# A change to a kernel

A Trainium2 kernel in Tile. Each change is traced through the code before it is run; then its result is given, and at the end why.

## The inputs

From the reference program:

~~~python
D_MODEL = 1024
BATCH = 1
SEQ = 512
DEPTH = 2
CHUNK = 64
N_MIXERS = 2
N_LAYERS_A = (DEPTH + N_MIXERS - 1) // N_MIXERS
N_LAYERS_B = DEPTH // N_MIXERS
CONV_A_WIDTH = 31
CONV_B_WIDTH = 3
N_GROUPS = 4
EXPERTS_PER_GROUP = 8
N_EXPERTS = N_GROUPS * EXPERTS_PER_GROUP
TOP_K = 2
D_EXPERT = D_MODEL // 2
ROUTE_BLOCK = 128
ALPHA = (2.0 * DEPTH) ** 0.25
BETA = (8.0 * DEPTH) ** -0.25
LN_EPS = 1e-5
kernel_name = "hybrid_conv_hmoe_deepnorm_adaln"
_drawn_inputs = setup_inputs
def setup_inputs(seed: int = 0) -> dict:
    key = jax.random.key(seed)
    ks = jax.random.split(key, 26)
    D, F = D_MODEL, D_EXPERT
    nrm = lambda k, shape, s: jax.random.normal(k, shape, jnp.float32) * s
    return {
        "x": nrm(ks[0], (BATCH, SEQ, D), 1.0),
        "c": nrm(ks[1], (BATCH, D), 1.0),
        "ada_w": nrm(ks[2], (DEPTH, D, 6 * D), 0.5 * D ** -0.5),
        "ada_b": nrm(ks[3], (DEPTH, 6 * D), 0.01),
        "a_w_in": nrm(ks[4], (N_LAYERS_A, D, 2 * D), D ** -0.5),
        "a_b_in": nrm(ks[5], (N_LAYERS_A, 2 * D), 0.01),
        "a_w_dw": nrm(ks[6], (N_LAYERS_A, CONV_A_WIDTH, D), CONV_A_WIDTH ** -0.5),
        "a_b_dw": nrm(ks[7], (N_LAYERS_A, D), 0.01),
        "a_ln_g": 1.0 + nrm(ks[8], (N_LAYERS_A, D), 0.01),
        "a_ln_b": nrm(ks[9], (N_LAYERS_A, D), 0.01),
        "a_w_out": nrm(ks[10], (N_LAYERS_A, D, D), BETA * D ** -0.5),
        "a_b_out": nrm(ks[11], (N_LAYERS_A, D), 0.01),
        "b_w_in": nrm(ks[12], (N_LAYERS_B, D, 3 * D), D ** -0.5),
        "b_w_dw": nrm(ks[13], (N_LAYERS_B, CONV_B_WIDTH, D), CONV_B_WIDTH ** -0.5),
        "b_w_out": nrm(ks[14], (N_LAYERS_B, D, D), BETA * D ** -0.5),
        "mix_ln_g": 1.0 + nrm(ks[15], (DEPTH, D), 0.01),
        "mix_ln_b": nrm(ks[16], (DEPTH, D), 0.01),
        "ffn_ln_g": 1.0 + nrm(ks[17], (DEPTH, D), 0.01),
        "ffn_ln_b": nrm(ks[18], (DEPTH, D), 0.01),
        "r_w_group": nrm(ks[19], (DEPTH, D, N_GROUPS), D ** -0.5),
        "r_b_group": nrm(ks[20], (DEPTH, N_GROUPS), 0.01),
        "r_w_expert": nrm(ks[21], (DEPTH, D, N_EXPERTS), D ** -0.5),
        "r_b_expert": nrm(ks[22], (DEPTH, N_EXPERTS), 0.01),
        "e_w_gate": nrm(ks[23], (DEPTH, N_EXPERTS, D, F), D ** -0.5),
        "e_w_up": nrm(ks[24], (DEPTH, N_EXPERTS, D, F), D ** -0.5),
        "e_w_down": nrm(ks[25], (DEPTH, N_EXPERTS, F, D), BETA * F ** -0.5),
    }
def setup_inputs(seed=0):
    import zlib
    import numpy as np
    out = dict(_drawn_inputs(seed))
    spreads = {}
    factors = {'a_b_in': 7.358,
     'a_b_dw': 4.652,
     'a_ln_g': 5.368,
     'a_ln_b': 7.573,
     'a_b_out': 3.825,
     'mix_ln_b': 2.744,
     'ffn_ln_g': 2.949,
     'ffn_ln_b': 8.099,
     'r_b_group': 4.645,
     'r_b_expert': 6.759}
    for name, (base, spread) in spreads.items():
        noise = np.random.default_rng([zlib.crc32(name.encode()), seed]).standard_normal(out[name].shape)
        drawn = base * np.exp(spread * noise) if base else spread * noise
        out[name] = __import__('jax').numpy.asarray(drawn.astype(out[name].dtype))
    for name, factor in factors.items():
        out[name] = (out[name] * factor).astype(out[name].dtype)
    return out
~~~

## The kernel

This version passes the check below.

~~~python
import math
from collections import deque
from contextlib import ExitStack
import concourse.bass as bass
import concourse.tile as tile
from concourse import mybir
from concourse._compat import with_exitstack
F32 = mybir.dt.float32
F32R = mybir.dt.float32r
BF = mybir.dt.bfloat16
I32 = mybir.dt.int32
AF = mybir.ActivationFunctionType
OP = mybir.AluOpType
AX = mybir.AxisListType
D = 1024
SEQ = 512
KD = 8
NQ = 4
DEPTH = 2
NE = 32
NP = NE // 2
NG = 4
CAP = 64
TAPS = 31
ALPHA = (2.0 * DEPTH) ** 0.25
EPS = 1e-5
RING = 6
NPE = 3
NW2 = 20
BIG = 1e30
FAR = 4096.0
@with_exitstack
def trunk_kernel(ctx: ExitStack, tc: tile.TileContext, x, c, ada_w, ada_b, a_w_in, a_b_in, a_w_dw, a_b_dw,
                 a_ln_g, a_ln_b, a_w_out, a_b_out, b_w_in, b_w_dw, b_w_out, mix_ln_g, mix_ln_b, ffn_ln_g,
                 ffn_ln_b, r_w_group, r_b_group, r_w_expert, r_b_expert, e_w_gate, e_w_up, e_w_down, out,
                 dbg=None, stop=None):
    nc = tc.nc
    sb = ctx.enter_context(tc.tile_pool(name="sb", bufs=1))
    pp = ctx.enter_context(tc.tile_pool(name="pp", bufs=1, space=bass.MemoryType.PSUM))
    ctx.enter_context(tc.manual_schedule())
    V, S, G, PE = nc.vector, nc.scalar, nc.gpsimd, nc.tensor
    def T(shape, dt, tag, bufs=1):
        return sb.tile(shape, dt, name=tag, tag=tag, bufs=bufs)
    def W(shape, dt=F32):
        return sb.tile(shape, dt, name="w2", tag="w2", bufs=NW2)
    def M(shape, dt=F32):
        return sb.tile(shape, dt, name="w4", tag="w4", bufs=4)
    PB = {"a": 4, "b": 2, "c": 2}
    def P(tag, shape=(128, 512)):
        return pp.tile(list(shape), F32, name="p" + tag, tag=tag, bufs=PB[tag])
    def bc(ap, shape):
        return ap.to_broadcast(shape)
    todo, have = deque(), deque()
    state = {"out": 0}
    def pump():
        while todo and state["out"] < RING:
            have.append(todo.popleft()())
            state["out"] += 1
    def unit():
        return have.popleft()
    def done(n=1):
        state["out"] -= n
        pump()
    def R(shape):
        return sb.tile(shape, F32, name="ring", tag="ring", bufs=RING)
    def u_ada(i, r, kp):
        def f():
            t = R([128, 2, 2048])
            nc.sync.dma_start(t, ada_w[i, kp * 256:(kp + 1) * 256, r * 2048:(r + 1) * 2048]
                              .rearrange("(k p) n -> p k n", p=128))
            return t
        return f
    def u_ain(q):
        def f():
            t = R([128, KD, 2, 256])
            for h in range(2):
                nc.sync.dma_start(t[:, :, h, :], a_w_in[0, :, h * D + q * 256:h * D + q * 256 + 256]
                                  .rearrange("(k p) n -> p k n", p=128))
            return t
        return f
    def u_bin(nb):
        def f():
            t = R([128, 3, KD, 128])
            for z, part in enumerate((1, 2, 0)):
                nc.sync.dma_start(t[:, z], b_w_in[0, :, part * D + nb * 128:part * D + nb * 128 + 128]
                                  .rearrange("(k p) n -> p k n", p=128))
            return t
        return f
    def u_out(w, h):
        def f():
            t = R([128, 4, D])
            nc.sync.dma_start(t, w[h * 512:(h + 1) * 512, :].rearrange("(k p) n -> p k n", p=128))
            return t
        return f
    def u_gu(i, g, kp):
        def f():
            t = R([128, 2, 2, 2, 512])
            for s in range(2):
                for z, w in enumerate((e_w_gate, e_w_up)):
                    nc.sync.dma_start(t[:, s, :, z, :], w[i, 2 * g + s, kp * 256:(kp + 1) * 256, :]
                                      .rearrange("(k p) n -> p k n", p=128))
            return t
        return f
    def u_dn(i, g, fp):
        def f():
            t = R([128, 2, 2, D])
            for s in range(2):
                nc.sync.dma_start(t[:, s], e_w_down[i, 2 * g + s, fp * 256:(fp + 1) * 256, :]
                                  .rearrange("(k p) n -> p k n", p=128))
            return t
        return f
    def q_ada(i, r):
        return [u_ada(i, r, kp) for kp in range(4)]
    todo += q_ada(0, 0)
    for q, rnd in enumerate(((0, 1), (0, 2), (1, 0), None)):
        todo.append(u_ain(q))
        if rnd:
            todo += q_ada(*rnd)
    todo += q_ada(1, 1)
    for i in range(DEPTH):
        if i == 1:
            todo += [u_bin(nb) for nb in range(KD)]
        todo += [u_out((a_w_out, b_w_out)[i][0], h) for h in range(2)]
        if i == 0:
            todo += q_ada(1, 2)
        for g in range(NP):
            todo += [u_gu(i, g, kp) for kp in range(4)] + [u_dn(i, g, fp) for fp in range(2)]
    X = T([128, NQ, D], F32, "X")
    nc.sync.dma_start(X, x[0].rearrange("(q p) d -> p q d", p=128))
    pump()
    def half(q, h):
        return X[:, q, h * 512:(h + 1) * 512]
    rows = [W([128, 128]) for _ in range(5)]
    RC = {}
    def prow(t, r, ap):
        n = ap.shape[0]
        S.dma_start(rows[t][r:r + n, :], ap)
        return r + n
    r = prow(0, 0, c.rearrange("o (r p) -> (o r) p", p=128))
    prow(0, r, ada_b.rearrange("l (r p) -> (l r) p", p=128))
    r = 0
    for name, ap in (("b_in", a_b_in), ("b_dw", a_b_dw), ("ln_g", a_ln_g), ("ln_b", a_ln_b), ("b_out", a_b_out),
                     ("mg", mix_ln_g), ("mb", mix_ln_b), ("fg", ffn_ln_g), ("fb", ffn_ln_b)):
        RC[name] = r
        r = prow(1, r, ap.rearrange("l (r p) -> (l r) p", p=128))
    n1 = r
    prow(2, 0, a_w_dw[0, :16].rearrange("k (r p) -> (k r) p", p=128))
    prow(3, 0, a_w_dw[0, 16:].rearrange("k (r p) -> (k r) p", p=128))
    prow(4, 0, b_w_dw[0].rearrange("k (r p) -> (k r) p", p=128))
    def load_router(i):
        t = W([128, KD, NG + NE])
        G.dma_start(t[:, :, :NG], r_w_group[i].rearrange("(k p) n -> p k n", p=128))
        G.dma_start(t[:, :, NG:], r_w_expert[i].rearrange("(k p) n -> p k n", p=128))
        return t
    rb = T([128, DEPTH, NG + NE], F32, "rb")
    for i in range(DEPTH):
        G.dma_start(rb[:, i, :NG], bc(r_b_group[i:i + 1, :], [128, NG]))
        G.dma_start(rb[:, i, NG:], bc(r_b_expert[i:i + 1, :], [128, NE]))
    jp = W([128, 128], I32)
    G.iota(jp, pattern=[[1, 128]], base=0, channel_multiplier=-1)
    ident = T([128, 128], F32, "ident")
    V.tensor_scalar(ident, jp, 0.0, None, op0=OP.is_equal)
    before = T([128, 128], BF, "before")
    V.tensor_scalar(before, jp, 0.0, None, op0=OP.is_gt)
    ones_b = T([128, 128], BF, "ones_b")
    V.memset(ones_b, 1.0)
    mean_w = W([128, 128])
    V.memset(mean_w, 1.0 / D)
    epst = T([128, 1], F32, "epst")
    V.memset(epst, EPS)
    slot = T([128, CAP], F32, "slot")
    G.iota(slot, pattern=[[1, CAP]], base=0, channel_multiplier=0, allow_small_or_imprecise_dtypes=True)
    rev = T([128, NE], F32, "rev")
    G.iota(rev, pattern=[[-1, NE]], base=NE, channel_multiplier=0, allow_small_or_imprecise_dtypes=True)
    lim = T([1, 8], F32, "lim")
    G.iota(lim, pattern=[[CAP, 8]], base=0, channel_multiplier=0, allow_small_or_imprecise_dtypes=True)
    side = T([128, 2], F32, "side")
    V.memset(side, 0.0)
    V.memset(side[:64, 0:1], 1.0)
    V.memset(side[64:, 1:2], 1.0)
    colA = T([128, 104], F32, "colA")
    colP = T([128, n1], F32, "colP")
    dwc = W([128, TAPS * 8])
    dwb = T([128, 24], F32, "dwb")
    for t, n, dst in ((0, 104, colA), (1, n1, colP), (2, 128, dwc[:, :128]), (3, 120, dwc[:, 128:]), (4, 24, dwb)):
        p = P("b")
        PE.transpose(p[:, :n], rows[t][:n, :], ident[:n, :n])
        V.tensor_copy(dst, p[:, :n])
    def pcol(name, j, n=1):
        return colP[:, RC[name] + j:RC[name] + j + n]
    cact = T([128, KD], F32, "cact")
    S.activation(cact, colA[:, :KD], AF.Silu)
    cw = W([128, KD, 32])
    V.tensor_copy(cw, bc(cact[:, :, None], [128, KD, 32]))
    mods = [T([128, 48], F32, f"mods{i}") for i in range(DEPTH)]
    def ada(i, r):
        p = P("b")
        for kp in range(4):
            w = unit()
            for kk in range(2):
                k = kp * 2 + kk
                for j in range(4):
                    PE.matmul(p[32 * j:32 * j + 32, :], cw[:, k, :], w[:, kk, j * 512:(j + 1) * 512],
                              start=k == 0, stop=k == KD - 1)
            done()
        s = W([128, 512])
        S.activation(s, p, AF.Copy)
        q = P("b")
        for b in range(4):
            PE.transpose(q[:, b * 128:(b + 1) * 128], s[:, b * 128:(b + 1) * 128], ident)
        o = r * 16
        V.tensor_add(mods[i][:, o:o + 16].rearrange("p (j b) -> p b j", b=4),
                     q.rearrange("p (b j r) -> p b j r", b=4, r=32)[:, :, :, 0],
                     colA[:, 8 + i * 48 + o:8 + i * 48 + o + 16].rearrange("p (j b) -> p b j", b=4))
        for v in (1, 2, 4, 5):
            if v // 2 == r:
                V.tensor_scalar(mod(i, v), mod(i, v), 1.0, None, op0=OP.add)
    def mod(i, v):
        return mods[i][:, v * 8:v * 8 + 8]
    def affine(g, b, sc, sh):
        a = T([128, KD], F32, "affA", 2)
        o = T([128, KD], F32, "affB", 2)
        V.tensor_mul(a, g, sc)
        V.tensor_mul(o, b, sc)
        V.tensor_add(o, o, sh)
        return a, o
    def row(cols, scale=1.0):
        res = []
        for h in range(2):
            p = P("b")
            for b in range(4):
                PE.transpose(p[:, b * 128:(b + 1) * 128], bc(cols[:, h * 4 + b:h * 4 + b + 1], [128, 128]), ident)
            res.append(W([128, 512]))
            S.activation(res[h], p, AF.Copy, scale=scale)
        return res
    def split(hi, lo, x, E=None):
        S.activation(hi, x, AF.Copy)
        (E or V).tensor_sub(lo, x, hi.bitcast(F32))
    def mm3(p, ah, al, bh, bl, start, stop):
        PE.matmul(p, ah, bh, start=start, stop=False)
        PE.matmul(p, ah, bl, start=False, stop=False)
        PE.matmul(p, al, bh, start=False, stop=stop)
    def ln(q):
        st = T([128, 2, 6], F32, "bst", 2)
        for h in range(2):
            V.bn_stats(st[:, h, :], half(q, h))
        mv = T([128, 4], F32, "mv", 2)
        V.bn_aggr(mv[:, 0:2], st)
        S.activation(mv[:, 2:3], mv[:, 1:2], AF.Sqrt, bias=epst, scale=1.0)
        V.reciprocal(mv[:, 2:3], mv[:, 2:3])
        V.tensor_scalar(mv[:, 3:4], mv[:, 0:1], mv[:, 2:3], -1.0, op0=OP.mult, op1=OP.mult)
        for h in range(2):
            S.activation(half(q, h), half(q, h), AF.Identity, bias=mv[:, 3:4], scale=mv[:, 2:3])
    def to_channels(q, a, o):
        res = []
        for h in range(2):
            p = P("b", (128, 4, 128))
            t = W([128, 4, 128])
            for b in range(4):
                k = h * 4 + b
                PE.transpose(p[:, b, :], X[:, q, k * 128:(k + 1) * 128], ident)
            for b in range(4):
                k = h * 4 + b
                if b % 2:
                    S.activation(t[:, b, :], p[:, b, :], AF.Identity, bias=o[:, k:k + 1], scale=a[:, k:k + 1])
                else:
                    V.tensor_scalar(t[:, b, :], p[:, b, :], a[:, k:k + 1], o[:, k:k + 1], op0=OP.mult, op1=OP.add)
            res.append(t)
        return res
    def scale_rows(q, a, o):
        for h in range(2):
            G.tensor_mul(half(q, h), half(q, h), a[h])
            G.tensor_add(half(q, h), half(q, h), o[h])
    def w_out(uT, grow, pre, after):
        w = [unit(), unit()]
        uh = T([128, KD, SEQ], F32R, "RB")
        ul = T([128, KD, SEQ], F32R, "RC")
        acc = {(q, h): P("bcaa"[q]) for q in range(NQ) for h in range(2)}
        def ready(k):
            pre(k)
            split(uh[:, k, :], ul[:, k, :], uT[k // 2][:, k % 2, :])
            ws = []
            for h in range(2):
                z = w[k // 4][:, k % 4, h * 512:(h + 1) * 512]
                V.tensor_mul(z, z, grow[h])
                ws.append((W([128, 512], F32R), W([128, 512], F32R)))
                split(*ws[h], z)
            if k % 4 == 3:
                done()
            return ws
        def prod(k, q, ws):
            qs = slice(q * 128, (q + 1) * 128)
            for h in range(2):
                mm3(acc[q, h], uh[:, k, qs], ul[:, k, qs], *ws[h], start=k == 0, stop=k == KD - 1)
        for k in range(KD - 2):
            ws = ready(k)
            for q in range(NQ):
                prod(k, q, ws)
        last = [ready(KD - 2), ready(KD - 1)]
        for q in range(NQ):
            for j in range(2):
                prod(KD - 2 + j, q, last[j])
            for h in range(2):
                V.tensor_add(half(q, h), half(q, h), acc[q, h])
            ln(q)
            if q:
                after(q - 1)
        after(NQ - 1)
    xT = [M([128, 2, SEQ]) for _ in range(4)]
    for k in range(KD):
        p = P("a")
        for q in range(NQ):
            PE.transpose(p[:, q * 128:(q + 1) * 128], X[:, q, k * 128:(k + 1) * 128], ident)
        if k % 2:
            S.activation(xT[k // 2][:, k % 2, :], p, AF.Copy)
        else:
            V.tensor_copy(xT[k // 2][:, k % 2, :], p)
    ada(0, 0)
    hT = T([128, KD, SEQ], F32, "RB")
    for k in range(KD):
        V.tensor_scalar(hT[:, k, :], xT[k // 2][:, k % 2, :], mod(0, 1)[:, k:k + 1], mod(0, 0)[:, k:k + 1],
                        op0=OP.mult, op1=OP.add)
    uT = [M([128, 2, SEQ]) for _ in range(4)]
    vt = [uT[k // 2][:, k % 2, :] for k in range(KD)]
    pm = P("c")
    ut = {}
    w = None
    def conv(nb):
        dg = W([128, NPE, 128])
        for j in range(NPE):
            S.activation(dg[:, j, :], ident, AF.Copy, scale=dwc[:, j * 8 + nb:j * 8 + nb + 1])
        p = P("b")
        for j in range(NPE):
            PE.matmul(p, dg[:, j, :], ut[nb][:, j:j + SEQ], start=j == 0, stop=j == NPE - 1)
        S.activation(vt[nb], p, AF.Identity, bias=pcol("b_dw", nb), scale=1.0)
        for j in range(NPE, TAPS):
            V.scalar_tensor_tensor(vt[nb], ut[nb][:, j:j + SEQ], dwc[:, j * 8 + nb:j * 8 + nb + 1], vt[nb],
                                   op0=OP.mult, op1=OP.add)
    def conv_mean(nb):
        PE.matmul(pm, mean_w, vt[nb], start=nb == 0, stop=nb == KD - 1)
    rounds = {1: (0, 1), 3: (0, 2), 5: (1, 0)}
    for nb in range(KD):
        if nb % 2 == 0:
            w = unit()
        s = slice((nb % 2) * 128, (nb % 2) * 128 + 128)
        pg, pa = P("a"), P("a")
        for p, h in ((pg, 1), (pa, 0)):
            for k in range(KD):
                PE.matmul(p, w[:, k, h, s], hT[:, k, :], start=k == 0, stop=k == KD - 1)
        sg = W([128, 512])
        S.activation(sg, pg, AF.Sigmoid, bias=pcol("b_in", 8 + nb), scale=1.0)
        u = ut[nb] = W([128, TAPS - 1 + SEQ])
        G.memset(u[:, :TAPS - 1], 0.0)
        V.scalar_tensor_tensor(u[:, TAPS - 1:], pa, pcol("b_in", nb), sg, op0=OP.add, op1=OP.mult)
        if nb % 2 == 1:
            done()
        if nb in rounds:
            ada(*rounds[nb])
            if nb == 1:
                grow = row(mod(0, 2))
                gb = row(pcol("b_out", 0, 8))
                for h in range(2):
                    G.tensor_mul(gb[h], gb[h], grow[h])
                    for q in range(NQ):
                        G.tensor_scalar(half(q, h), half(q, h), ALPHA, None, op0=OP.mult)
                        G.tensor_add(half(q, h), half(q, h), gb[h])
        conv(nb)
        if nb >= 1:
            conv_mean(nb - 1)
    ada(1, 1)
    conv_mean(KD - 1)
    pv = P("c")
    for k in range(KD):
        V.tensor_sub(vt[k], vt[k], pm)
        sq = W([128, 512])
        S.activation(sq, vt[k], AF.Square)
        PE.matmul(pv, mean_w, sq, start=k == 0, stop=k == KD - 1)
    rs = W([128, 512])
    S.activation(rs, pv, AF.Sqrt, bias=epst, scale=1.0)
    V.reciprocal(rs, rs)
    def conv_norm(k):
        V.tensor_mul(vt[k], vt[k], rs)
        S.activation(vt[k], vt[k], AF.Silu, bias=pcol("ln_b", k), scale=pcol("ln_g", k))
    pre = conv_norm
    for i in range(DEPTH):
        aff, off = affine(pcol("mg", i * 8, 8), pcol("mb", i * 8, 8), mod(i, 4), mod(i, 3))
        rw = load_router(i)
        L = W([128, NQ, NG + NE])
        def after(q):
            hr = to_channels(q, aff, off)
            p = P("c")
            for k in range(KD):
                PE.matmul(p[:, :NG + NE], hr[k // 4][:, k % 4, :], rw[:, k, :], start=k == 0, stop=k == KD - 1)
            V.tensor_add(L[:, q, :], p[:, :NG + NE], rb[:, i, :])
        w_out(uT, grow, pre, after)
        nh = T([128, NQ, D], F32R, "RB")
        nl = T([128, NQ, D], F32R, "RC")
        for q in range(NQ):
            split(nh[:, q, :], nl[:, q, :], X[:, q, :], G)
        if i == 0:
            ada(1, 2)
        arow = row(pcol("mg", i * 8, 8), ALPHA)
        brow = row(pcol("mb", i * 8, 8), ALPHA)
        GF = row(mod(i, 5))
        for q in range(NQ):
            scale_rows(q, arow, brow)
        if dbg is not None and stop == f"mix{i}":
            nc.sync.dma_start(dbg.rearrange("(q p) d -> p q d", p=128), X)
            return
        def t4(n, tag, dt=F32):
            return T([128, NQ, n], dt, "r_" + tag)
        def b4(ap, n):
            return bc(ap[:, :, None], [128, NQ, n])
        Lg, Le = L[:, :, :NG], L[:, :, NG:]
        def first_max(src, n, tag):
            m = T([128, NQ], F32, "r_m" + tag)
            V.tensor_reduce(m, src, axis=AX.X, op=OP.max)
            o = W([128, NQ, n])
            V.tensor_tensor(o, src, b4(m, n), op=OP.is_equal)
            V.tensor_mul(o, o, bc(rev[:, None, NE - n:], [128, NQ, n]))
            k = T([128, NQ], F32, "r_k" + tag)
            V.tensor_reduce(k, o, axis=AX.X, op=OP.max)
            V.tensor_tensor(o, o, b4(k, n), op=OP.is_equal)
            return m, o
        gm, go = first_max(Lg, NG, "g")
        ge = t4(NG, "ge")
        V.tensor_sub(ge, Lg, b4(gm, NG))
        S.activation(ge, ge, AF.Exp)
        V.tensor_scalar(go, go, -1.0, BIG, op0=OP.add, op1=OP.mult)
        for g in range(NG):
            V.tensor_add(Le[:, :, g * 8:g * 8 + 8], Le[:, :, g * 8:g * 8 + 8], b4(go[:, :, g], 8))
        m1, o1 = first_max(Le, NE, "1")
        V.scalar_tensor_tensor(Le, o1, -BIG, Le, op0=OP.mult, op1=OP.add)
        m2, o2 = first_max(Le, NE, "2")
        O = W([128, NQ, NE], BF)
        V.tensor_add(O, o1, o2)
        V.tensor_sub(m2, m2, m1)
        S.activation(m2, m2, AF.Exp)
        pos = P("c", (128, NQ, 128))
        for q in range(NQ):
            for j in range(q):
                PE.matmul(pos[:, q, :NE], ones_b, O[:, j, :], start=j == 0, stop=False)
            PE.matmul(pos[:, q, :NE], before, O[:, q, :], start=q == 0, stop=True)
        cnt = P("c")
        for q in range(NQ):
            PE.matmul(cnt[:, :NE], ones_b, O[:, q, :], start=q == 0, stop=q == NQ - 1)
        Vd = T([128, NQ, NE], F32, "Vd")
        V.scalar_tensor_tensor(Vd, pos[:, :, :NE], FAR, O, op0=OP.add, op1=OP.mult)
        V.tensor_scalar(Vd, Vd, -FAR, None, op0=OP.add)
        gw = T([128, NQ], F32, "r_gw")
        V.tensor_reduce(gw, ge, axis=AX.X, op=OP.add)
        V.reciprocal(gw, gw)
        w1 = T([128, NQ], F32, "r_w1")
        V.tensor_scalar(w1, m2, 1.0, None, op0=OP.add)
        V.reciprocal(w1, w1)
        V.tensor_mul(w1, w1, gw)
        V.tensor_mul(m2, m2, w1)
        Wd = T([128, NQ, NE], F32, "Wd")
        V.tensor_mul(o1, o1, b4(w1, NE))
        V.tensor_mul(o2, o2, b4(m2, NE))
        V.tensor_add(Wd, o1, o2)
        nbf = W([1, NE, 8])
        V.tensor_tensor(nbf, bc(cnt[:1, :NE, None], [1, NE, 8]), bc(lim[:, None, :], [1, NE, 8]), op=OP.is_gt)
        nbs = W([1, NE + NP + 1])
        V.tensor_reduce(nbs[:, :NE], nbf, axis=AX.X, op=OP.add)
        V.tensor_reduce(nbs[:, NE:NE + NP], nbs[:, :NE].rearrange("o (p s) -> o p s", s=2), axis=AX.X, op=OP.max)
        V.tensor_reduce(nbs[:, NE + NP:], nbs[:, :NE], axis=AX.X, op=OP.max)
        nbi = T([1, NE + NP + 1], I32, "nbi")
        V.tensor_copy(nbi, nbs)
        if dbg is not None and stop == f"route{i}":
            nc.sync.dma_start(dbg[:, :128].rearrange("(q p) d -> p q d", p=128)[:, :, :32], Vd)
            nc.sync.dma_start(dbg[:, 128:256].rearrange("(q p) d -> p q d", p=128)[:, :, :32], Wd)
            return
        ov = [W([128, 512]) for _ in range(2)]
        ox = [W([128, 4, 2 * CAP]) for _ in range(2)]
        def blocks(j):
            return nc.values_load(nbi[:1, j:j + 1], min_val=0, max_val=SEQ // CAP)
        def hits(dst, e):
            V.tensor_tensor(dst, bc(slot[:, None, :], [128, dst.shape[1], CAP]),
                            bc(e[:, :, None], [128, dst.shape[1], CAP]), op=OP.is_equal)
        def onehot4(e):
            t = [W([128, 2, 4 * CAP], F32R) for _ in range(2)]
            for j in range(4):
                for h in range(2):
                    hits(t[h][:, :, j * CAP:(j + 1) * CAP], Vd[:, 2 * h:2 * h + 2, e + j])
            return t
        def gather(oh, dst, k0):
            for k2 in (k0, k0 + 2):
                p = P("c", (128, 2, 4 * CAP))
                for k in (k2, k2 + 1):
                    for q in range(NQ):
                        for z, src in enumerate((nh, nl)):
                            PE.matmul(p[:, k - k2], src[:, q, k * 128:(k + 1) * 128], oh[q // 2][:, q % 2, :],
                                      start=q == 0 and z == 0, stop=q == NQ - 1 and z == 1)
                for k in (k2, k2 + 1):
                    S.activation(dst[:, k - k0], p[:, k - k2], AF.Identity, bias=off[:, k:k + 1],
                                 scale=aff[:, k:k + 1])
        def cmat(ohq, C=None):
            p = P("c")
            for q in range(NQ):
                PE.transpose(p[:, q * 128:(q + 1) * 128], ohq(q), ident)
            if C is None:
                C = W([128, 512], F32R)
            S.activation(C, p, AF.Copy)
            return C
        def slot_weights(ohq, e, n):
            p = P("c")
            for q in range(NQ):
                PE.matmul(p[:, :n], ohq(q), Wd[:, q, e:e + n], start=q == 0, stop=q == NQ - 1)
            w = T([128, 3], F32, "ws", 4)
            if n == 1:
                V.tensor_copy(w[:, 2:3], p[:, :1])
            else:
                V.scalar_tensor_tensor(w[:, :2], p[:, :2], 1.0, side, op0=OP.mult, op1=OP.mult, accum_out=w[:, 2:3])
            return w[:, 2:3]
        def split_y(y):
            yh, yl = W([128, 512], F32R), W([128, 512], F32R)
            split(yh, yl, y)
            return yh, yl
        def add_out(q, d, p):
            V.tensor_add(half(q, d), half(q, d), p)
        def block_in(g, base):
            t = W([128, NQ, 2 * CAP], F32R)
            for s in range(2):
                e = T([128, NQ], F32, "eb", 2)
                V.tensor_scalar(e, Vd[:, :, 2 * g + s], -float(base), None, op0=OP.add)
                hits(t[:, :, s * CAP:(s + 1) * CAP], e)
            xt = [W([128, 512]) for _ in range(2)]
            for h in range(2):
                p = P("c")
                for q in range(NQ):
                    for z, src in enumerate((nh, nl)):
                        PE.matmul(p, t[:, q, :], src[:, q, h * 512:(h + 1) * 512], start=q == 0 and z == 0,
                                  stop=q == NQ - 1 and z == 1)
                if h:
                    V.tensor_copy(xt[h], p)
                else:
                    S.activation(xt[h], p, AF.Copy)
            for h in range(2):
                p = P("c", (128, 4, 128))
                for b in range(4):
                    PE.transpose(p[:, b, :], xt[h][:, b * 128:(b + 1) * 128], ident)
                for b in range(4):
                    k = h * 4 + b
                    if b % 2:
                        S.activation(ox[h][:, b], p[:, b, :], AF.Identity, bias=off[:, k:k + 1], scale=aff[:, k:k + 1])
                    else:
                        V.tensor_scalar(ox[h][:, b], p[:, b, :], aff[:, k:k + 1], off[:, k:k + 1], op0=OP.mult,
                                        op1=OP.add)
        def block_gate_up(s, wk, h):
            p = P("c")
            for k in range(4):
                for f in range(2):
                    PE.matmul(p[f * 64:f * 64 + 64, :], ox[h][:, k, s * CAP:(s + 1) * CAP], wk(k, f), start=k == 0,
                              stop=k == 3)
            if h == 0:
                V.tensor_copy(ov[s], p)
                return
            V.tensor_add(ov[s], ov[s], p)
            S.activation(ov[s][:, :256], ov[s][:, :256], AF.Silu)
            V.tensor_mul(ov[s][:, :256], ov[s][:, :256], ov[s][:, 256:])
        def block_tiles():
            return W([128, 512]), W([128, 512], F32R), W([128, 512], F32R), W([128, 512], F32R)
        def block_down(e, s, base, wk, tiles):
            y, C, yh, yl = tiles
            t = y.rearrange("p (q c) -> p q c", q=NQ)
            p = P("c")
            for b in range(2):
                PE.transpose(p[:, b * 128:(b + 1) * 128], ov[s][:, b * 128:(b + 1) * 128], ident)
            V.tensor_copy(ov[s][:, 256:], p[:, :256])
            eb = T([128, NQ], F32, "eb", 2)
            V.tensor_scalar(eb, Vd[:, :, e], -float(base), None, op0=OP.add)
            for j in range(2):
                hits(t[:, :, j * CAP:(j + 1) * CAP], eb)
            w = slot_weights(lambda q: t[:, q, :], e, 1)
            cmat(lambda q: t[:, q, :], C)
            p = P("c")
            for f in range(4):
                b, h = f % 2, f // 2
                o = 256 + b * 128 + h * 64
                for d in range(2):
                    PE.matmul(p[d * 64:d * 64 + 64, :], ov[s][:, o:o + 64], wk(f, d), start=f == 0, stop=f == 3)
            for d in range(2):
                z = slice(d * 64, d * 64 + 64)
                V.scalar_tensor_tensor(y[z], p[z], w[z], GF[d][z], op0=OP.mult, op1=OP.mult)
            split(yh, yl, y)
            for q in range(NQ):
                for d in range(2):
                    p = P("b")
                    z = slice(d * 64, d * 64 + 64)
                    for j in range(2):
                        PE.matmul(p, C[z, q * 128:(q + 1) * 128], (yh, yl)[j][z], start=j == 0, stop=j == 1)
                    add_out(q, d, p)
        def second(g, nmax, f, first):
            with tc.If(nmax > 1):
                t = first()
                for s in range(2):
                    n = blocks(2 * g + s)
                    with tc.If(n > 1):
                        f(2 * g + s, s, t)
        def combine(pend, j):
            if pend is not None:
                C, ys = pend
                q, d = divmod(j, 2)
                p = P("b")
                for z in range(2):
                    PE.matmul(p, C[:, q * 128:(q + 1) * 128], ys[d][z], start=z == 0, stop=z == 1)
                add_out(q, d, p)
        ohs = [onehot4(0), onehot4(4)]
        xes = [[M([128, 4, 4 * CAP]) for _ in range(2)] for _ in range(1)]
        for h in range(2):
            gather(ohs[0], xes[0][h], 4 * h)
        pend = None
        for g in range(NP):
            Q, j = divmod(g, 2)
            nmax = blocks(NE + g)
            pgu = [P("a"), P("a")]
            for h in range(2):
                w = [unit(), unit()]
                for k in range(4):
                    for z in range(2):
                        for s in range(2):
                            o = (2 * j + s) * CAP
                            PE.matmul(pgu[z][s * 64:s * 64 + 64, :], xes[Q][h][:, k, o:o + CAP],
                                      w[k // 2][:, s, k % 2, z, :], start=h == 0 and k == 0, stop=h == 1 and k == 3)
                    combine(pend, 4 * h + k)
                second(g, nmax, lambda e, s, t: block_gate_up(
                    s, lambda k, f: w[k // 2][:, s, k % 2, :, f * 256:(f + 1) * 256], h),
                    (lambda: block_in(g, CAP)) if h == 0 else (lambda: None))
                done(2)
            hid = W([128, 512])
            S.activation(hid, pgu[0], AF.Silu)
            V.tensor_mul(hid, hid, pgu[1])
            if Q + 1 < NP // 2:
                if j == 0:
                    xes.append([M([128, 4, 4 * CAP]) for _ in range(2)])
                gather(ohs[Q + 1], xes[Q + 1][j], 4 * j)
            pt = P("c")
            for b in range(4):
                PE.transpose(pt[:, b * 128:(b + 1) * 128], hid[:, b * 128:(b + 1) * 128], ident)
            hT = W([128, 512])
            S.activation(hT, pt, AF.Copy)
            ohq = lambda q: ohs[Q][q // 2][:, q % 2, j * 128:(j + 1) * 128].bitcast(F32)
            ws = slot_weights(ohq, 2 * g, 2)
            C = cmat(ohq)
            w = [unit(), unit()]
            pd = [P("a"), P("a")]
            for f in range(4):
                for d in range(2):
                    for s in range(2):
                        PE.matmul(pd[d][s * 64:s * 64 + 64, :], hT[:, f * 128 + s * 64:f * 128 + s * 64 + 64],
                                  w[f // 2][:, s, f % 2, d * 512:(d + 1) * 512], start=f == 0, stop=f == 3)
            ys = []
            for d in range(2):
                y = W([128, 512])
                V.scalar_tensor_tensor(y, pd[d], ws, GF[d], op0=OP.mult, op1=OP.mult)
                ys.append(split_y(y))
            pend = (C, ys)
            if j == 1 and Q + 2 < NP // 2:
                ohs.append(onehot4(4 * Q + 8))
            second(g, nmax, lambda e, s, t: block_down(
                e, s, CAP, lambda f, d: w[f // 2][:, s, f % 2, d * 512:(d + 1) * 512], t), block_tiles)
            done(2)
        for z in range(8):
            combine(pend, z)
        nall = blocks(NE + NP)
        with tc.If(nall > 2):
            for e in range(NE):
                n = blocks(e)
                g, s = divmod(e, 2)
                with tc.If(n > 2):
                    V.tensor_scalar(Vd[:, :, e], Vd[:, :, e], -float(CAP), None, op0=OP.add)
                    with tc.For_i(2, n):
                        V.tensor_scalar(Vd[:, :, e], Vd[:, :, e], -float(CAP), None, op0=OP.add)
                        wt = M([128, 2, 512])
                        def wk_gu(k0):
                            def f(k, h):
                                if h == 0:
                                    for z, src in enumerate((e_w_gate, e_w_up)):
                                        nc.sync.dma_start(wt[:, z, :], src[i, e, (k0 + k) * 128:(k0 + k + 1) * 128, :])
                                return wt[:, :, h * 256:(h + 1) * 256]
                            return f
                        def wk_d(f, d):
                            if d == 0:
                                nc.sync.dma_start(wt.rearrange("p a b -> p (a b)"),
                                                  e_w_down[i, e, f * 128:(f + 1) * 128, :])
                            return wt[:, d, :]
                        block_in(g, 0)
                        block_gate_up(s, wk_gu(0), 0)
                        block_gate_up(s, wk_gu(4), 1)
                        block_down(e, s, 0, wk_d, block_tiles())
        if dbg is not None and stop == f"moe{i}":
            nc.sync.dma_start(dbg.rearrange("(q p) d -> p q d", p=128), X)
            return
        sc = ALPHA if i == 0 else 1.0
        arow = row(pcol("fg", i * 8, 8), sc)
        brow = row(pcol("fb", i * 8, 8), sc)
        if i == DEPTH - 1:
            for q in range(NQ):
                ln(q)
                for h in range(2):
                    E = V if h else G
                    E.tensor_mul(half(q, h), half(q, h), arow[h])
                    E.tensor_add(half(q, h), half(q, h), brow[h])
                nc.sync.dma_start(out[0, q * 128:(q + 1) * 128, :], X[:, q, :])
            break
        aff, off = affine(pcol("fg", i * 8, 8), pcol("fb", i * 8, 8), mod(1, 1), mod(1, 0))
        hh = T([128, KD, SEQ], F32R, "RB")
        hl = T([128, KD, SEQ], F32R, "RC")
        for q in range(NQ):
            ln(q)
            qs = slice(q * 128, (q + 1) * 128)
            for h, t in enumerate(to_channels(q, aff, off)):
                split(hh[:, 4 * h:4 * h + 4, qs], hl[:, 4 * h:4 * h + 4, qs], t)
            scale_rows(q, arow, brow)
        uT = [M([128, 2, SEQ]) for _ in range(4)]
        def weights(nb):
            w = unit()
            res = []
            for z in range(3):
                for h in range(2):
                    s = W([128, 4, 128], F32R), W([128, 4, 128], F32R)
                    split(*s, w[:, z, 4 * h:4 * h + 4, :])
                    res.append(s)
            done()
            return res
        nxt = weights(0)
        for nb in range(KD):
            ws = nxt
            pw = [P("a") for _ in range(3)]
            for z in range(3):
                for k in range(KD):
                    wh, wl = ws[2 * z + k // 4]
                    mm3(pw[z], wh[:, k % 4, :], wl[:, k % 4, :], hh[:, k, :], hl[:, k, :], start=k == 0,
                        stop=k == KD - 1)
            if nb + 1 < KD:
                nxt = weights(nb + 1)
            sg = W([128, 512])
            S.activation(sg, pw[0], AF.Copy)
            u = W([128, 2 + SEQ])
            G.memset(u[:, :2], 0.0)
            V.tensor_mul(u[:, 2:], sg, pw[1])
            t = W([128, 512])
            V.tensor_scalar(t, u[:, :SEQ], dwb[:, nb:nb + 1], None, op0=OP.mult)
            for j in (1, 2):
                V.scalar_tensor_tensor(t, u[:, j:j + SEQ], dwb[:, j * 8 + nb:j * 8 + nb + 1], t, op0=OP.mult,
                                       op1=OP.add)
            V.tensor_mul(uT[nb // 2][:, nb % 2, :], t, pw[2])
        grow = row(mod(1, 2))
        pre = lambda k: None
_INS = ['x', 'c', 'ada_w', 'ada_b', 'a_w_in', 'a_b_in', 'a_w_dw', 'a_b_dw', 'a_ln_g', 'a_ln_b', 'a_w_out', 'a_b_out',
        'b_w_in', 'b_w_dw', 'b_w_out', 'mix_ln_g', 'mix_ln_b', 'ffn_ln_g', 'ffn_ln_b', 'r_w_group', 'r_b_group',
        'r_w_expert', 'r_b_expert', 'e_w_gate', 'e_w_up', 'e_w_down']
_OUTS = [((1, 512, 1024), 'float32')]
def kernel(**inputs):
    import numpy as _np
    import concourse.bacc as _bacc
    import concourse.tile as _tile
    from concourse import mybir as _mybir
    from concourse.bass_utils import run_bass_kernel_spmd as _run
    nc = _bacc.Bacc("TRN2", target_bir_lowering=False, num_devices=1)
    arrays, args = {}, []
    for name in _INS:
        a = _np.ascontiguousarray(inputs[name])
        arrays[f"in_{name}_dram"] = a
        args.append(nc.dram_tensor(f"in_{name}_dram", a.shape, _mybir.dt.from_np(a.dtype), kind="ExternalInput").ap())
    for i, (shape, dtype) in enumerate(_OUTS):
        dt = _mybir.dt.from_np(_np.dtype(dtype))
        args.append(nc.dram_tensor(f"out_{i}_dram", shape, dt, kind="ExternalOutput").ap())
    with _tile.TileContext(nc) as tc:
        trunk_kernel(tc, *args)
    r = _run(nc, [arrays], core_ids=[0])
    got = tuple(r.results[0][f"out_{i}_dram"] for i in range(len(_OUTS)))
    return got[0]
~~~

## The check

Each version is built for the chip and then run in the instruction-level simulator with its race detector on. The run must end, and the outputs must be finite and agree with the reference within bounds. A version can fail by a data race, a semaphore race, a deadlock, NaN or inf, wrong values, a read of memory that it has not written, or a refusal by the build. The simulator fills memory that was never written with NaN and refuses most reads of bytes that still belong to an earlier tile. Tile gives a tile its slot at its first write; tiles of one tag take their slots in the order in which the code first writes them, while other ready work may be reordered; a deadlock over slots is found when the kernel is built.

## Change 1, to the kernel above

~~~diff
--- before.py
+++ after.py
@@ -461,11 +461,13 @@
         V.tensor_add(Wd, o1, o2)
         nbf = W([1, NE, 8])
         V.tensor_tensor(nbf, bc(cnt[:1, :NE, None], [1, NE, 8]), bc(lim[:, None, :], [1, NE, 8]), op=OP.is_gt)
-        nbs = W([1, NE + NP + 1])
+        nbs = W([1, NE + 2 * NP + 1])
         V.tensor_reduce(nbs[:, :NE], nbf, axis=AX.X, op=OP.add)
         V.tensor_reduce(nbs[:, NE:NE + NP], nbs[:, :NE].rearrange("o (p s) -> o p s", s=2), axis=AX.X, op=OP.max)
-        V.tensor_reduce(nbs[:, NE + NP:], nbs[:, :NE], axis=AX.X, op=OP.max)
-        nbi = T([1, NE + NP + 1], I32, "nbi")
+        V.tensor_copy(nbs[:, NE + NP:NE + NP + 1], nbs[:, NE:NE + 1])
+        V.tensor_tensor(nbs[:, NE + NP + 1:NE + 2 * NP], nbs[:, NE:NE + NP - 1], nbs[:, NE + 1:NE + NP], op=OP.max)
+        V.tensor_reduce(nbs[:, NE + 2 * NP:], nbs[:, :NE], axis=AX.X, op=OP.max)
+        nbi = T([1, NE + 2 * NP + 1], I32, "nbi")
         V.tensor_copy(nbi, nbs)
         if dbg is not None and stop == f"route{i}":
             nc.sync.dma_start(dbg[:, :128].rearrange("(q p) d -> p q d", p=128)[:, :, :32], Vd)
@@ -485,16 +487,16 @@
                     hits(t[h][:, :, j * CAP:(j + 1) * CAP], Vd[:, 2 * h:2 * h + 2, e + j])
             return t
         def gather(oh, dst, k0):
-            for k2 in (k0, k0 + 2):
-                p = P("c", (128, 2, 4 * CAP))
-                for k in (k2, k2 + 1):
-                    for q in range(NQ):
-                        for z, src in enumerate((nh, nl)):
-                            PE.matmul(p[:, k - k2], src[:, q, k * 128:(k + 1) * 128], oh[q // 2][:, q % 2, :],
-                                      start=q == 0 and z == 0, stop=q == NQ - 1 and z == 1)
-                for k in (k2, k2 + 1):
-                    S.activation(dst[:, k - k0], p[:, k - k2], AF.Identity, bias=off[:, k:k + 1],
-                                 scale=aff[:, k:k + 1])
+            p = P("c", (128, 2, 4 * CAP))
+            for k in (k0, k0 + 1):
+                for q in range(NQ):
+                    for z, src in enumerate((nh, nl)):
+                        PE.matmul(p[:, k - k0], src[:, q, k * 128:(k + 1) * 128], oh[q // 2][:, q % 2, :],
+                                  start=q == 0 and z == 0, stop=q == NQ - 1 and z == 1)
+            k = k0
+            S.activation(dst[k // 4][:, k % 4], p[:, 0], AF.Identity, bias=off[:, k:k + 1], scale=aff[:, k:k + 1])
+            k = k0 + 1
+            V.tensor_scalar(dst[k // 4][:, k % 4], p[:, 1], aff[:, k:k + 1], off[:, k:k + 1], op0=OP.mult, op1=OP.add)
         def cmat(ohq, C=None):
             p = P("c")
             for q in range(NQ):
@@ -519,13 +521,13 @@
             return yh, yl
         def add_out(q, d, p):
             V.tensor_add(half(q, d), half(q, d), p)
-        def block_in(g, base):
-            t = W([128, NQ, 2 * CAP], F32R)
+        def block_in(g, base, tiles):
+            t = tiles[1].rearrange("p (q c) -> p q c", q=NQ)
+            xt = (tiles[0], tiles[4])
             for s in range(2):
                 e = T([128, NQ], F32, "eb", 2)
                 V.tensor_scalar(e, Vd[:, :, 2 * g + s], -float(base), None, op0=OP.add)
                 hits(t[:, :, s * CAP:(s + 1) * CAP], e)
-            xt = [W([128, 512]) for _ in range(2)]
             for h in range(2):
                 p = P("c")
                 for q in range(NQ):
@@ -560,9 +562,9 @@
             S.activation(ov[s][:, :256], ov[s][:, :256], AF.Silu)
             V.tensor_mul(ov[s][:, :256], ov[s][:, :256], ov[s][:, 256:])
         def block_tiles():
-            return W([128, 512]), W([128, 512], F32R), W([128, 512], F32R), W([128, 512], F32R)
+            return W([128, 512]), W([128, 512], F32R), W([128, 512], F32R), W([128, 512], F32R), W([128, 512])
         def block_down(e, s, base, wk, tiles):
-            y, C, yh, yl = tiles
+            y, C, yh, yl, _ = tiles
             t = y.rearrange("p (q c) -> p q c", q=NQ)
             p = P("c")
             for b in range(2):
@@ -591,29 +593,35 @@
                     for j in range(2):
                         PE.matmul(p, C[z, q * 128:(q + 1) * 128], (yh, yl)[j][z], start=j == 0, stop=j == 1)
                     add_out(q, d, p)
-        def second(g, nmax, f, first):
-            with tc.If(nmax > 1):
-                t = first()
+        def each(g, f, first=lambda: None):
+            n = blocks(NE + g)
+            with tc.If(n > 1):
+                first()
                 for s in range(2):
                     n = blocks(2 * g + s)
                     with tc.If(n > 1):
-                        f(2 * g + s, s, t)
+                        f(2 * g + s, s)
+        def second_down(g, w, t):
+            each(g, lambda e, s: block_down(e, s, CAP, lambda f, d: w[f // 2][:, s, f % 2, d * 512:(d + 1) * 512], t))
+        def second_gate_up(g, w, h, t=None):
+            each(g, lambda e, s: block_gate_up(s, lambda k, f: w[k // 2][:, s, k % 2, :, f * 256:(f + 1) * 256], h),
+                 (lambda: block_in(g, CAP, t)) if h == 0 else (lambda: None))
         def combine(pend, j):
             if pend is not None:
                 C, ys = pend
-                q, d = divmod(j, 2)
+                d, q = divmod(j, 4)
                 p = P("b")
                 for z in range(2):
                     PE.matmul(p, C[:, q * 128:(q + 1) * 128], ys[d][z], start=z == 0, stop=z == 1)
                 add_out(q, d, p)
         ohs = [onehot4(0), onehot4(4)]
-        xes = [[M([128, 4, 4 * CAP]) for _ in range(2)] for _ in range(1)]
-        for h in range(2):
-            gather(ohs[0], xes[0][h], 4 * h)
-        pend = None
+        xes = [[M([128, 4, 4 * CAP]) for _ in range(2)]]
+        for k in range(0, KD, 2):
+            gather(ohs[0], xes[0], k)
+        pend = wd = None
         for g in range(NP):
             Q, j = divmod(g, 2)
-            nmax = blocks(NE + g)
+            ohq = lambda q: ohs[Q][q // 2][:, q % 2, j * 128:(j + 1) * 128].bitcast(F32)
             pgu = [P("a"), P("a")]
             for h in range(2):
                 w = [unit(), unit()]
@@ -623,33 +631,45 @@
                             o = (2 * j + s) * CAP
                             PE.matmul(pgu[z][s * 64:s * 64 + 64, :], xes[Q][h][:, k, o:o + CAP],
                                       w[k // 2][:, s, k % 2, z, :], start=h == 0 and k == 0, stop=h == 1 and k == 3)
-                    combine(pend, 4 * h + k)
-                second(g, nmax, lambda e, s, t: block_gate_up(
-                    s, lambda k, f: w[k // 2][:, s, k % 2, :, f * 256:(f + 1) * 256], h),
-                    (lambda: block_in(g, CAP)) if h == 0 else (lambda: None))
+                    if h or k:
+                        combine(pend, 4 * h + k - 1)
+                    if h and k == 1:
+                        ws = slot_weights(ohq, 2 * g, 2)
+                        C = cmat(ohq)
+                if h == 0:
+                    n = blocks(NE + NP + g)
+                    with tc.If(n > 1):
+                        t = block_tiles()
+                        if g:
+                            second_down(g - 1, wd, t)
+                        second_gate_up(g, w, 0, t)
+                    if g:
+                        done(2)
+                else:
+                    second_gate_up(g, w, 1)
                 done(2)
             hid = W([128, 512])
             S.activation(hid, pgu[0], AF.Silu)
             V.tensor_mul(hid, hid, pgu[1])
+            combine(pend, 7)
             if Q + 1 < NP // 2:
                 if j == 0:
                     xes.append([M([128, 4, 4 * CAP]) for _ in range(2)])
-                gather(ohs[Q + 1], xes[Q + 1][j], 4 * j)
+                gather(ohs[Q + 1], xes[Q + 1], 4 * j)
             pt = P("c")
             for b in range(4):
                 PE.transpose(pt[:, b * 128:(b + 1) * 128], hid[:, b * 128:(b + 1) * 128], ident)
             hT = W([128, 512])
-            S.activation(hT, pt, AF.Copy)
-            ohq = lambda q: ohs[Q][q // 2][:, q % 2, j * 128:(j + 1) * 128].bitcast(F32)
-            ws = slot_weights(ohq, 2 * g, 2)
-            C = cmat(ohq)
-            w = [unit(), unit()]
+            V.tensor_copy(hT, pt)
+            if Q + 1 < NP // 2:
+                gather(ohs[Q + 1], xes[Q + 1], 4 * j + 2)
+            wd = [unit(), unit()]
             pd = [P("a"), P("a")]
             for f in range(4):
                 for d in range(2):
                     for s in range(2):
                         PE.matmul(pd[d][s * 64:s * 64 + 64, :], hT[:, f * 128 + s * 64:f * 128 + s * 64 + 64],
-                                  w[f // 2][:, s, f % 2, d * 512:(d + 1) * 512], start=f == 0, stop=f == 3)
+                                  wd[f // 2][:, s, f % 2, d * 512:(d + 1) * 512], start=f == 0, stop=f == 3)
             ys = []
             for d in range(2):
                 y = W([128, 512])
@@ -658,12 +678,12 @@
             pend = (C, ys)
             if j == 1 and Q + 2 < NP // 2:
                 ohs.append(onehot4(4 * Q + 8))
-            second(g, nmax, lambda e, s, t: block_down(
-                e, s, CAP, lambda f, d: w[f // 2][:, s, f % 2, d * 512:(d + 1) * 512], t), block_tiles)
-            done(2)
+        with tc.If(blocks(NE + NP - 1) > 1):
+            second_down(NP - 1, wd, block_tiles())
+        done(2)
         for z in range(8):
-            combine(pend, z)
-        nall = blocks(NE + NP)
+            combine(pend, z % 2 * 4 + z // 2)
+        nall = blocks(NE + 2 * NP)
         with tc.If(nall > 2):
             for e in range(NE):
                 n = blocks(e)
@@ -685,10 +705,11 @@
                                 nc.sync.dma_start(wt.rearrange("p a b -> p (a b)"),
                                                   e_w_down[i, e, f * 128:(f + 1) * 128, :])
                             return wt[:, d, :]
-                        block_in(g, 0)
+                        t = block_tiles()
+                        block_in(g, 0, t)
                         block_gate_up(s, wk_gu(0), 0)
                         block_gate_up(s, wk_gu(4), 1)
-                        block_down(e, s, 0, wk_d, block_tiles())
+                        block_down(e, s, 0, wk_d, t)
         if dbg is not None and stop == f"moe{i}":
             nc.sync.dma_start(dbg.rearrange("(q p) d -> p q d", p=128), X)
             return
~~~

### Trace

1. The diff by hunk.
- Routing: `nbs`/`nbi` grow from 49 to 65 columns, with pair maxima of neighbouring groups added.
- `gather`: one "c" bank per call, two channels, evacuated by ScalarE and VectorE.
- `block_in`: scratch comes from `tiles`, not its own W tiles.
- `block_tiles`: five w2 tiles, not four.
- `each`, `second_down`, `second_gate_up` replace `second`; `combine` walks d outer, q inner.
- Group loop: down block of g-1 moves into the If at h=0 of g; `wd` ring tiles are held longer; `slot_weights`/`cmat` move to h=1, k=1.
- Tail: last down block, combine order, `nall` index; the For_i body shares one tile set.

2. Do the new columns get written before `V.tensor_copy(nbi, nbs)`? Columns 0..31 and 32..47 are as before. Column 48 copies column 32. The tensor_tensor writes 49..63 (15 columns) from 32..46 and 33..47. Column 64 is the reduce. All 65 are written, and input and output ranges are disjoint. `blocks(NE + NP + g)` reads 48 at g=0 (the maximum of pair 0), 49 at g=1 (pairs 0, 1) and 63 at g=15 (pairs 14, 15). The outer If therefore covers both nested Ifs. `blocks(NE + 2 * NP)` is 64, the overall maximum, and `blocks(NE + NP - 1)` is 47, pair 15.

3. Does `gather` cover all channels? Before the loop, k = 0, 2, 4, 6 fill `dst[0]` and `dst[1]`. In the loop, j=0 gives k0 = 0 and 2, and j=1 gives 4 and 6, so `xes[Q+1]` is complete before group 2Q+2 reads it. The p tile is 2×256 fp32 = 2 KiB, one bank. The first channel's group stops before the second's `start` clears the bits. Clearing leaves data alone, so p[:, 0] survives.

4. Do ScalarE on p[:, 0] and VectorE on p[:, 1] collide? The Trainium skill's PSUM page says two engines in one bank and quadrant raise an error even on disjoint columns. The framework's tracker serializes any same-bank pair of engines within one tensor, and both reads are of the one tile p. That closes it. The affine is `mult` by aff then `add` off, equal to the activation's scale and bias; the [128,1] scalars are both fp32.

5. w4 slots: at j=0, `xes.append` adds two to `xes[Q]`'s two, making four of four. `xes[Q-1]` was last read at the preceding group's h=1. No shortage.

6. Can the ring run dry? `out` is 6. At g=1, h=0, two tiles are held as `wd` and four are in `have`; two are taken. After the If, `done(2)` twice refills four. h=1 takes two and returns two, then `wd` takes two. At g=0 only one `done(2)` runs at h=0. Totals: g=0 returns 4, g=1..15 return 6 each, the tail returns 2, so 96 for 16×6 units. The refill DMAs are issued after the deferred down block has been written in code, so the old tiles' reads precede them.

7. Is w2 (20 slots) exhausted? At the h=0 If with g from 1 to 13, the live tiles are GF 2, ov 2, ox 2, `ohs[Q]` and `ohs[Q+1]` 4, pend C 1 and ys 4: 15. `block_tiles` adds 5, making exactly 20. Other candidates: `hid`, `hT` and both `y` of g-1 have had their last reads; `arow`, `brow`, `L`, `rw`, o1, o2, O and nbs are finished; `cw` ended at `ada(1, 2)`; `dwc` and `mean_w` ended in the mixer. At h=1 the new C makes 16 and `hid` 17, while pend lasts until `combine(pend, 7)`. After that pend's five are free before `hT`. While ys is built: 10 + C + 4 + one y = 16. When `ohs.append` runs at j=1, `ohs[Q]` has had its last read at h=1, so the four-tile count holds. The sum fits with no spare.

8. Does the deferred down block find its data? Group g-1 wrote `ov[s]` in gate-up h=0 and h=1 under `blocks(2*(g-1)+s) > 1`. At group g, `second_down(g - 1, wd, t)` stands before `second_gate_up(g, w, 0, t)`, which is the first to overwrite the half `ov[s][:, :256]` that it reads. Conditions for writer and reader are the same expert count. `wd` is reassigned only after h=1 of g, and the lambdas are called immediately, so it names g-1's weights. `ox` is written by `block_in(g)` and read in that group's h=0 and h=1.

9. Shared scratch: `block_down` leaves y, C, yh, yl; then `block_in` writes `tiles[1]` (F32R) as the one-hot, with both s halves filled across the four q. Its matmuls against nh and nl stay F32R on both sides. `xt` is `tiles[0]` and `tiles[4]`, F32, each fully written before transposing with the F32 ident. Earlier reads of C and y are tracked on the same tiles, so overwrites wait. At g=0 `yh` and `yl` are never written; with slots given at first write they take none, and nobody reads them.

10. In For_i, one set serves `block_in` then `block_down`. `block_down` rewrites y as the one-hot, fills C by `cmat`, then writes y in both partition halves. Each is written before it is read. Vd's base subtraction there is unchanged.

11. `combine` indices: calls 0..2 at h=0, 3..6 at h=1, 7 after `hid`. With `divmod(j, 4)` these are d=0, q=0..3 then d=1, q=0..3: eight distinct. The tail gives 0,4,1,5,2,6,3,7, all eight. Reordering changes only fp32 summation order in X. pend is replaced after call 7.

12. PSUM counts: "a" holds `pgu` 2 and earlier `pd` 2, four of four. "c" is taken by `slot_weights` then `cmat`, each evacuated at once. "b" serves combine. `ws` has four slots and one lives across h=1 to the ys writes, with block_down's own allocated in a later If. `ohq` at h=1 reads `ohs[Q]`, written at least a group earlier.

13. Weighing: no fault was found. The riskiest new access is the five-tile scratch inside the h=0 If while C and ys are pending; the count of exactly 20 against `NW2 = 20` closes it. Next is the same-bank evacuation by two engines, closed by the tracker. Remaining doubt lies in the unwritten `yh`/`yl` at g=0 and register use in the deeper Ifs, on which the printed lines show no failure. The forecast is a pass.

Verdict before the run: it passes the check (chance of passing: 86 in 100).

### Result

The version passed the check.

## Why change 1 passed

A near version deadlocked:

~~~text
DeadlockException: Deadlock detected!
Tile w2_2274 (needed by I-2258, BassTileConditionalBlock from kernel.py::643) is waiting for a slot of tag 'w2' (without tag= or offset=, a tile's tag is its name) of pool 'sb' (bufs=20); only 15 of that tag's slots are held (by w2_1650, w2_1657, w2_1753, w2_1754, w2_1755, w2_1756, w2_1757, w2_1758, w2_1767, w2_1768, w2_2030, w2_2204, w2_2205, w2_2210, w2_2211), but this control-flow block can't start until as many are free as its body uses.
If the tiles on a line above must be live at the same time, raise bufs= for their tag or give some of them another tag.
  line 792, in kernel: with _tile.TileContext(nc) as tc:
~~~

From that version to this one (the hunks that bear on the fault; 2 others are left out):

~~~diff
--- before.py
+++ after.py
@@ -522,11 +522,11 @@
         def add_out(q, d, p):
             V.tensor_add(half(q, d), half(q, d), p)
-        def block_in(g, base):
-            t = W([128, NQ, 2 * CAP], F32R)
+        def block_in(g, base, tiles):
+            t = tiles[1].rearrange("p (q c) -> p q c", q=NQ)
+            xt = (tiles[0], tiles[4])
             for s in range(2):
                 e = T([128, NQ], F32, "eb", 2)
                 V.tensor_scalar(e, Vd[:, :, 2 * g + s], -float(base), None, op0=OP.add)
                 hits(t[:, :, s * CAP:(s + 1) * CAP], e)
-            xt = [W([128, 512]) for _ in range(2)]
             for h in range(2):
                 p = P("c")
@@ -563,7 +563,7 @@
             V.tensor_mul(ov[s][:, :256], ov[s][:, :256], ov[s][:, 256:])
         def block_tiles():
-            return W([128, 512]), W([128, 512], F32R), W([128, 512], F32R), W([128, 512], F32R)
+            return W([128, 512]), W([128, 512], F32R), W([128, 512], F32R), W([128, 512], F32R), W([128, 512])
         def block_down(e, s, base, wk, tiles):
-            y, C, yh, yl = tiles
+            y, C, yh, yl, _ = tiles
             t = y.rearrange("p (q c) -> p q c", q=NQ)
             p = P("c")
@@ -597,16 +597,14 @@
             n = blocks(NE + g)
             with tc.If(n > 1):
-                t = first()
+                first()
                 for s in range(2):
                     n = blocks(2 * g + s)
                     with tc.If(n > 1):
-                        f(2 * g + s, s, t)
-        def second_down(g, w):
-            each(g, lambda e, s, t: block_down(
-                e, s, CAP, lambda f, d: w[f // 2][:, s, f % 2, d * 512:(d + 1) * 512], t), block_tiles)
-        def second_gate_up(g, w, h):
-            each(g, lambda e, s, t: block_gate_up(
-                s, lambda k, f: w[k // 2][:, s, k % 2, :, f * 256:(f + 1) * 256], h),
-                (lambda: block_in(g, CAP)) if h == 0 else (lambda: None))
+                        f(2 * g + s, s)
+        def second_down(g, w, t):
+            each(g, lambda e, s: block_down(e, s, CAP, lambda f, d: w[f // 2][:, s, f % 2, d * 512:(d + 1) * 512], t))
+        def second_gate_up(g, w, h, t=None):
+            each(g, lambda e, s: block_gate_up(s, lambda k, f: w[k // 2][:, s, k % 2, :, f * 256:(f + 1) * 256], h),
+                 (lambda: block_in(g, CAP, t)) if h == 0 else (lambda: None))
         def combine(pend, j):
             if pend is not None:
@@ -642,13 +640,12 @@
                     n = blocks(NE + NP + g)
                     with tc.If(n > 1):
+                        t = block_tiles()
                         if g:
-                            second_down(g - 1, wd)
-                        second_gate_up(g, w, 0)
+                            second_down(g - 1, wd, t)
+                        second_gate_up(g, w, 0, t)
                     if g:
                         done(2)
                 else:
-                    n = blocks(NE + g)
-                    with tc.If(n > 1):
-                        second_gate_up(g, w, 1)
+                    second_gate_up(g, w, 1)
                 done(2)
             hid = W([128, 512])
~~~

The tightest place is the outer `with tc.If(n > 1)` at `h == 0`, for `g` of 1 or more. There `pend` still holds one C and four split tiles, beside GF 2, `ov` 2, `ox` 2 and, up to g = 13, two one-hot pairs 4: 15 of `NW2 = 20`. That matches the message's "only 15 of that tag's slots are held".

As the message puts it, this control-flow block can't start until as many slots are free as its body uses; GF, `ov` and `ox` hold theirs already. Five are free.

In the near version this body held `block_down`'s four tiles from `block_tiles`, plus `block_in`'s own `t` and two `xt`: seven. The build refused to start the block. A peak count with reuse between the two nested Ifs would have been four and would have fitted, so the body very likely counts all seven.

Here `t = block_tiles()` makes five tiles once. `second_down(g - 1, wd, t)` uses the first four, then `second_gate_up(g, w, 0, t)` passes them on, and `block_in` takes `tiles[1]` for the one-hot and `(tiles[0], tiles[4])` for `xt`. Five needed meets five free. The reuse is sound because each tile is rewritten before it is read, and Tile orders it after the down block's reads.

On a chip. No chip run of this version is shown, and a pass in the simulator leaves that open.

The trace in hindsight. The forecast was right. Step 7 decided it: 15 live tiles plus 5 is exactly 20, and the near version's message confirms the 15. Step 9 closed the data side of sharing the scratch. Step 7 never states that a conditional block needs all its slots before it starts; its sum used all five together, so it held anyway. The pass settles step 13's open doubts about unwritten `yh` and `yl` at g=0 and about registers in the deeper Ifs, as far as build and simulator go.

To carry over. When two optional pieces of work are moved under one Tile conditional whose body uses no more than `bufs` tiles of the tag, add every new tile of the tag that its whole body writes to those live across it, and compare the sum with `bufs`; the message shows that the block waits for all of them before it starts.
